# A change to a kernel

A Trainium2 kernel in Tile. Each change is traced through the code before it is run; then its result is given, and at the end why.

## The inputs

From the reference program:

~~~python
D_MODEL = 2048
BATCH = 1
SEQ = 256
DEPTH = 1
SSM_WIDTH = D_MODEL // 2
SSM_GROUP = 16
SSM_GROUPS = SSM_WIDTH // SSM_GROUP
SSM_STATE = 64
ATTN_WIDTH = D_MODEL - SSM_WIDTH
HEAD_DIM = 128
N_HEADS = ATTN_WIDTH // HEAD_DIM
DILATED_BRANCHES = ((128, 1), (512, 4), (2048, 16))
FFN_HIDDEN = ((8 * D_MODEL + 3 * 256 - 1) // (3 * 256)) * 256
IN_PROJ_WIDTH = SSM_WIDTH + 3 * ATTN_WIDTH
N_MOD = 6
DT_MIN = 1e-3
DT_MAX = 1e-1
NORM_EPS = 1e-6
MASK_VALUE = -1e30
DEPTH_2 = 2
GRID_W = 64
CTX_LEN = 256
ROPE_THETA = 10000.0
Q_BLOCK = 128
LN_EPS = 1e-6
RMS_EPS = 1e-6
A_HEADS = 8
A_Q_LORA = 768
A_KV_LORA = 512
A_NOPE = 128
A_ROPE = 64
A_V = 128
A_SCALE = (A_NOPE + A_ROPE) ** -0.5
B_HEADS = 8
B_KV_HEADS = 2
B_GROUP = B_HEADS // B_KV_HEADS
B_HEAD_DIM = 128
B_SCALE = B_HEAD_DIM ** -0.5
A_WIDTH = A_HEADS * A_V
B_WIDTH = B_HEADS * B_HEAD_DIM
ATTN_WIDTH_2 = A_WIDTH + B_WIDTH
C_EXPAND = 2
C_WIDTH = C_EXPAND * D_MODEL
C_GROUPS = 16
N_EVEN = (DEPTH_2 + 1) // 2
def setup_inputs(seed=0):
    out = dict(first_inputs(seed))
    for name, value in second_inputs(seed + 1).items():
        if name != "x":
            out[name + "_2"] = value
    return out
def setup_inputs(seed=0):
    import zlib
    import numpy as np
    out = dict(_drawn_inputs(seed))
    spreads = {}
    factors = {'norm1_w': 8.0,
     'ssm_a_re': 64.0,
     'ssm_a_im': 64.0,
     'ssm_log_dt': 64.0,
     'ssm_b_re': 64.0,
     'ssm_b_im': 64.0,
     'ssm_c_re': 64.0,
     'ssm_c_im': 64.0,
     'q_norm_w': 8.0,
     'k_norm_w': 8.0,
     'norm2_w': 8.0,
     'ctx_2': 8.0,
     'c_ctx_2': 5.682,
     'ada_b_2': 8.0,
     'ln_b_2': 4.135,
     'w_in_attn_2': 3.416,
     'wq_b_2': 8.0,
     'q_lora_norm_2': 8.0,
     'kv_lora_norm_2': 8.0,
     'wkv_b_2': 5.081,
     'q_norm_b_2': 24.734,
     'k_norm_b_2': 26.119,
     'w_out_attn_2': 3.517}
    for name, (base, spread) in spreads.items():
        noise = np.random.default_rng([zlib.crc32(name.encode()), seed]).standard_normal(out[name].shape)
        drawn = base * np.exp(spread * noise) if base else spread * noise
        out[name] = __import__('jax').numpy.asarray(drawn.astype(out[name].dtype))
    for name, factor in factors.items():
        out[name] = (out[name] * factor).astype(out[name].dtype)
    return out
~~~

## The kernel

This version passes the check below. Parts that the changes do not touch are left out, as marked.

~~~python
from contextlib import ExitStack
import concourse.bass as bass
import concourse.tile as tile
from concourse import mybir
from concourse._compat import with_exitstack
F32 = mybir.dt.float32
F32R = mybir.dt.float32r
I32 = mybir.dt.int32
AF = mybir.ActivationFunctionType
ALU = mybir.AluOpType
AX = mybir.AxisListType
PSUM = bass.MemoryType.PSUM
D = 2048
ND = D // 128
HID = 5632
EPS = 1e-6
ALPHA = 2.0 ** 0.5
# ... lines 18 to 24 stand in the diff
        self.hi_t = []
        self.lo_t = []
    def hi(self, k, t):
        return self.hi_t[k // self.per][:, k % self.per, t * 128:(t + 1) * 128]
    def lo(self, k, t):
        return self.lo_t[k // self.per][:, k % self.per, t * 128:(t + 1) * 128]
class Lane:
    def __init__(self, gen):
        self.gen = gen
        self.debt = 0.0
        self.marks = set()
        self.done = False
        self.hold = None
    def _next(self):
        try:
            r = next(self.gen)
        except StopIteration:
            self.done = True
            return
        if isinstance(r, str):
            self.marks.add(r)
        else:
            self.debt -= r
    def advance(self, amount):
        if self.done:
            return
# ... lines 51 to 62 left out
def kernel_body(ctx: ExitStack, tc: tile.TileContext, A, out, stop=None, dump=None):
    nc = tc.nc
    V, S, G, PE, SY = nc.vector, nc.scalar, nc.gpsimd, nc.tensor, nc.sync
    const = ctx.enter_context(tc.tile_pool(name="const", bufs=1))
    wp = ctx.enter_context(tc.tile_pool(name="wp", bufs=1))
    sl = ctx.enter_context(tc.tile_pool(name="sl", bufs=1))
# ... lines 69 to 71 left out
    NSLAB = 19 - T["raw"]
    NRAW = T["raw"]
    SIDE = T["side"]
# ... lines 75 to 78 left out
    def slab(shape, dt=F32):
        return sl.tile(shape, dt, name=uname("sl"), tag="sl", bufs=NSLAB)
# ... lines 81 to 87 left out
    def ps_mm():
        return pp.tile([128, 512], F32, name=uname("mm"), tag="mm", bufs=4)
# ... lines 90 to 92 left out
        return pp.tile([128, 512], F32, name=uname("at"), tag="at", bufs=2)
# ... lines 94 to 97 left out
    def mm(o, l, r, start, stop):
        PE.matmul(o, l, r, start=start, stop=stop)
# ... lines 100 to 110 left out
    S.activation(out=condT[:, 0:16], in_=pc0[:, 0:16], func=AF.Silu)
# ... lines 112 to 119 left out
        V.tensor_scalar(out=w, in0=src, scalar1=float(scale), scalar2=EPS, op0=ALU.mult, op1=ALU.add)
        V.tensor_scalar(out=yi, in0=w.bitcast(I32), scalar1=1, scalar2=None, op0=ALU.logical_shift_right)
        V.tensor_scalar(out=yi, in0=yi, scalar1=-1, scalar2=0x5F3759DF, op0=ALU.mult, op1=ALU.add)
        V.tensor_scalar(out=w, in0=w, scalar1=-0.5, scalar2=None, op0=ALU.mult)
# ... lines 124 to 134 left out
    def split(src, hi, lo):
        S.copy(hi, src)
        V.tensor_sub(lo, src, hi.bitcast(F32))
    def transposes(src, n, nt, evac):
        cpb = 512 // (nt * 128)
        for c0 in range(0, n, cpb):
# ... lines 141 to 152 left out
    def raw_tile(src, n):
        raw = wp.tile([128, 2, 512], F32, name=uname("raw"), tag="raw", bufs=NRAW)
        SY.dma_start(raw[:, :, 0:n], src.rearrange("(k p) n -> p k n", p=128))
        return raw
    def full_tile(src, n):
        tag = "wh" if count[0] % 2 else "wl"
        raw = wp.tile([128, 2, 512], F32, name=uname(tag), tag=tag, bufs=3)
        SY.dma_start(raw[:, :, 0:n], src.rearrange("(k p) n -> p k n", p=128))
        return raw
    def wtile(W, r, cols, n, ns=None):
        raw = wp.tile([128, 2, 512], F32, name=uname("raw"), tag="raw", bufs=NRAW)
        o = 0
        for c, m in cols:
            SY.dma_start(raw[:, :, o:o + m], W[r:r + 256, c:c + m].rearrange("(k p) n -> p k n", p=128))
            o += m
        if ns:
            wh, wl = ns([128, 2, 512], F32R), ns([128, 2, 512], F32R)
        else:
            wh = wp.tile([128, 2, 512], F32R, name=uname("wh"), tag="wh", bufs=3)
            wl = wp.tile([128, 2, 512], F32R, name=uname("wl"), tag="wl", bufs=3)
        split(raw[:, :, 0:n], wh[:, :, 0:n], wl[:, :, 0:n])
        return wh, wl
    def gemm_full(act, W, c0, n, nk):
        ps = [ps_mm() for _ in range(2)]
        for k2 in range(0, nk, 2):
            raw = full_tile(W[k2 * 128:(k2 + 2) * 128, c0:c0 + n], n)
            for kk in range(2):
                k = k2 + kk
                for t in range(2):
                    mm(ps[t][:, 0:n], act[k // 4][:, k % 4, t * 128:(t + 1) * 128], raw[:, kk, 0:n],
                       k == 0, k == nk - 1)
            tick()
        return ps
    def gemm(parts, W, r0, nk, c0, n, korder=None, stagger=0, ns=None, lead=0, between=None):
        ps = [ps_mm() for _ in parts]
        cols = c0 if isinstance(c0, list) else [(c0, n)]
        ks = korder or list(range(nk))
        held = []
        def products(k2, wh, wl, a, t, o):
            for k in (k2, k2 + 1):
                mm(o[:, 0:n], a.hi(k, t), wh[:, k % 2, 0:n], k == ks[0], False)
                mm(o[:, 0:n], a.hi(k, t), wl[:, k % 2, 0:n], False, False)
                mm(o[:, 0:n], a.lo(k, t), wh[:, k % 2, 0:n], False, k == ks[-1])
        for i, k2 in enumerate(ks[0::2]):
            extra = nk // 2 - stagger <= i < nk // 2 - 3 or i < lead - 3
            held.append((k2, *wtile(W, r0 + k2 * 128, cols, n, ns if extra else None)))
            if lead - 1 <= i < nk // 2 - stagger or i == nk // 2 - 1:
                for (a, t), o in zip(parts, ps):
                    for h in held:
                        products(*h, a, t, o)
                    if i == lead - 1 and t == 0:
                        between()
                held = []
            tick()
        return ps
    def ada_acc():
        return wp.tile([128, 1024], F32, name=uname("acc"), tag="acc", bufs=2)
    def ada_add(acc, raw, vec, kk, first=False):
        c = condT[:, vec + kk:vec + kk + 1]
        if first:
            V.tensor_scalar(out=acc, in0=raw, scalar1=c, scalar2=None, op0=ALU.mult)
        else:
            V.scalar_tensor_tensor(out=acc, in0=raw, scalar=c, in1=acc, op0=ALU.mult, op1=ALU.add)
    def ada_col(acc, n):
        b = ps_tp()
        for j in range(n):
            mm(b[:, j:j + 1], acc[:, j * 128:(j + 1) * 128], ones[:, 0:1], True, True)
# ... lines 220 to 228 left out
    def ada_gen(W, bc, col0, vecs, accs, row=False):
# ... lines 230 to 234 left out
        for kk in range(ND):
            raw = wp.tile([128, 2, 512], F32, name=uname("raw"), tag="raw", bufs=NRAW)
            rf = raw.rearrange("p k n -> p (k n)")
# ... lines 238 to 248 left out
    def ada_cols(accs, outs, add, mul=None):
        b = ps_tp()
        for j in range(2 * len(accs)):
            mm(b[32 * j:32 * j + 32], e0, accs[j // 2][:, (j % 2) * 512:(j % 2 + 1) * 512], True, True)
        cols = ada_turn(b, 512, 64 * len(accs))
        for i, (d, c0, bc) in enumerate(outs):
# ... lines 255 to 260 left out
    def ada_row(accs, dst):
        b = ps_tp()
        for j in range(4):
            mm(b[32 * j:32 * j + 32], e0, accs[j // 2][:, (j % 2) * 512:(j % 2 + 1) * 512], True, True)
# ... lines 265 to 268 left out
        for h in range(2):
            dst[h] = slab([128, 1024])
            SY.dma_start(dst[h], d[h:h + 1].rearrange("o j n -> o (j n)").to_broadcast([128, 1024]))
    def ada_quad(b, W, r, c0, n, last):
        m = 1024 // n
        raws = []
        for q in range(0, 4, m):
            raw = wp.tile([128, m, n], F32, name=uname("raw"), tag="raw", bufs=NRAW)
            SY.dma_start(raw, W[(r + q) * 128:(r + q + m) * 128, c0:c0 + n].rearrange("(k p) n -> p k n", p=128))
            raws.append(raw)
            yield 1.0
        for j in range(4):
            mm(b[32 * j:32 * j + 32, 0:n], cz[:, r + j], raws[j // m][:, j % m], r == 0, last)
    def ada_pe(W, i, chunks, dst, add, mul=None):
        for c in chunks:
            b = ps_mm()
            for r in range(0, ND, 4):
                yield from ada_quad(b, W, r, i * D + c * 512, 512, r == ND - 4)
            cols = ada_turn(b, 512, 128)
            o = dst[:, c * 4:c * 4 + 4]
            bc = i * ND + c * 4
# ... lines 290 to 293 left out
    def colt():
        return const.tile([128, ND], F32, name=uname("col"))
# ... lines 296 to 301 left out
    def ada_all():
        def cols(W, bc, i, v, dst, add):
            accs = [ada_acc() for _ in range(2)]
            yield from zipped(*(ada_gen(W, bc, i * D + h * 1024, [v], [accs[h]]) for h in range(2)))
            ada_cols(accs, [(dst, 8 * h, bc + i * ND + 8 * h) for h in range(2)], add)
# ... lines 307 to 311 left out
        def half(W, i, dst, add, mul):
            acc = ada_acc()
            yield from ada_gen(W, 0, i * D, [C_C], [acc])
            ada_cols([acc], [(dst, 0, i * ND)], add, mul)
        def cols1(i, dst, add, mul):
            return zipped(half(w_ada, i, dst, add, mul), ada_pe(w_ada, i, (2, 3), dst, add, mul))
# ... lines 318 to 324 left out
        for dsts, i, add in (((shl, shc), 0, 0.0), ((scl, scc), 1, 1.0)):
            for h in range(2):
                accs = [ada_acc() for _ in range(2)]
                yield from ada_gen(aw[0], 96, i * D + h * 1024, [C_C2, C_CC], accs)
                ada_cols(accs, [(d, 8 * h, 96 + i * ND + 8 * h) for d in dsts], add)
# ... lines 330 to 337 left out
    lanes["ada"] = Lane(ada_all())
    rate["ada"] = 0.0
    def add_split(act, src, ns):
        h = ns(src.shape, F32R)
        l = ns(src.shape, F32R)
        split(src, h, l)
        act.hi_t.append(h)
        act.lo_t.append(l)
    def modulated(xn, s_col, sh_col, ns=slab):
        act = Act(4)
        for c in range(0, ND, 4):
            modulate(act, xn, s_col, sh_col, ns, c)
        return act
    def modulated2(xn, s_col, sh_col, ns, dve):
        act = Act(4)
        for _ in range(4):
            act.hi_t.append(ns([128, 4, 256], F32R))
            act.lo_t.append(ns([128, 4, 256], F32R))
        def make(t):
            for g in range(4):
# ... lines 358 to 361 left out
                for c in range(4):
                    k = 4 * g + c
                    c_ = slice(c * 128, (c + 1) * 128)
# ... lines 365 to 369 left out
                                     scale=s_col[:, k:k + 1], bias=sh_col[:, k:k + 1])
                t_ = slice(t * 128, (t + 1) * 128)
                split(f.rearrange("p (c n) -> p c n", c=4), act.hi_t[g][:, :, t_], act.lo_t[g][:, :, t_])
        make(0)
        return act, lambda: make(1)
    def modulate(act, xn, s_col, sh_col, ns, k0):
        cur = {}
        def evac(b, c0, m):
            if c0 == 0:
                cur["f"] = slab([128, 4, 256])
            for c in range(m):
                k = k0 + c0 + c
                S.activation(out=cur["f"][:, c0 + c], in_=b[:, c], func=AF.Identity,
                             scale=s_col[:, k:k + 1], bias=sh_col[:, k:k + 1])
        transposes(lambda c, t: xn(k0 + c, t), 4, 2, evac)
        add_split(act, cur["f"], ns)
    b1 = ExitStack()
    sp = b1.enter_context(tc.tile_pool(name="sp", bufs=1))
    negd = sp.tile([128, 384], F32)
    cnt = sp.tile([128, 384], F32)
    maskb = sp.tile([128, 6], F32)
    cz = sp.tile([128, ND, 32], F32)
    V.memset(cz, 0.0)
    S.copy(cz[:, :, 0], condT[:, 0:16])
    def load_x(src, t, h):
        xt = slab([128, 1024])
        SY.dma_start(xt, src[0, t * 128:(t + 1) * 128, h * 1024:(h + 1) * 1024])
        return xt
    uT = []
    def ssm():
        big = sp.tile([32, 16, 128], F32, name=uname("ssm_h"), tag="ssm_h")
        pool32 = [big[:, i] for i in range(16)]
        s32 = pool32.pop
        are, aim = s32(), s32()
        SY.dma_start(are, A["ssm_a_re"][0].rearrange("(gg g2) n -> gg (g2 n)", g2=2))
        SY.dma_start(aim, A["ssm_a_im"][0].rearrange("(gg g2) n -> gg (g2 n)", g2=2))
        dtl = sp.tile([32, 2], F32, name=uname("dt"))
        SY.dma_start(dtl, A["ssm_log_dt"].rearrange("o (gg g2) -> (o gg) g2", g2=2))
        dt = sp.tile([32, 2], F32, name=uname("dt"))
        S.activation(out=dt, in_=dtl, func=AF.Exp)
        def tt(i0, i1, op, o=None):
            o = s32() if o is None else o
            V.tensor_tensor(out=o, in0=i0, in1=i1, op=op)
            return o
        def ts(i0, a, op0, b=None, op1=None, o=None):
            o = s32() if o is None else o
            if b is None:
                V.tensor_scalar(out=o, in0=i0, scalar1=a, scalar2=None, op0=op0)
            else:
                V.tensor_scalar(out=o, in0=i0, scalar1=a, scalar2=b, op0=op0, op1=op1)
            return o
        mag, ang = s32(), s32()
        for g in range(2):
            c = slice(64 * g, 64 * g + 64)
            V.tensor_scalar(out=mag[:, c], in0=are[:, c], scalar1=dt[:, g:g + 1], scalar2=None, op0=ALU.mult)
            V.tensor_scalar(out=ang[:, c], in0=aim[:, c], scalar1=dt[:, g:g + 1], scalar2=None, op0=ALU.mult)
        S.activation(out=mag, in_=mag, func=AF.Exp)
        trig = []
        BIG = 12582912.0
        for quarter in (0.25, 0.0):
# ... lines 430 to 440 left out
            trig.append(tt(r, mag, ALU.mult, o=r))
# ... lines 442 to 446 left out
        V.reciprocal(out=den, in_=den)
# ... lines 448 to 472 left out
        V.tensor_scalar(out=co[:, 1, 0], in0=co[:, 0, 1], scalar1=-1.0, scalar2=None, op0=ALU.mult)
# ... lines 474 to 476 left out
        def products(half):
            gs = slice(16 * half, 16 * half + 16)
            prt = [slab([128, 4, 256]) for _ in range(2)]
            pr = [prt[j // 4][:, j % 4] for j in range(8)]
            prs.append(pr)
            bre, bim = bb[:, half, 0], bb[:, half, 1]
# ... lines 483 to 497 left out
        def expand(half):
            ex = sp.tile([128, 2, 16, 128], F32, name=uname("ssm_h"), tag="ssm_h")
            for comp in range(2):
                e = ex[:, comp].rearrange("p k (j g c) -> p k j g c", j=4, g=2)
                for j in range(4):
                    for g in range(2):
                        S.activation(out=e[:, :, j, g], in_=prs[half][2 * j + comp].rearrange("p (g c) -> p g c", c=16),
                                     func=AF.Copy, scale=maskb[:, g:g + 1])
                yield 0.5
            ct = slab([128, 2, 4, 128])
            for comp in range(2):
                cx = w2([128, 4, 2, 64], "wb")
                for g in range(2):
                    S.activation(out=cx[:, :, g], in_=cn[:, comp, 4 * half:4 * half + 4], func=AF.Copy,
                                 scale=maskb[:, 2 + 2 * comp + g:3 + 2 * comp + g])
                b = ps_tp()
                for kk in range(4):
                    PE.transpose(b[:, kk * 128:(kk + 1) * 128], cx[:, kk].rearrange("p g n -> p (g n)"), ident)
# ... lines 516 to 518 left out
            V.tensor_tensor(out=cc[:, :, 16 * half:16 * half + 16], in0=c_[:, :, :, 0], in1=c_[:, :, :, 1], op=ALU.add)
            bt = sp.tile([128, 2, 16, 128], F32, name=uname("ssm_b"), tag="ssm_b", bufs=2)
            bls.append(bt)
# ... lines 522 to 529 left out
            for kk in range(4):
                for comp in range(2):
                    for i in range(4):
                        mm(b[32 * i:32 * i + 32, kk * 128:(kk + 1) * 128], ct[:, comp, kk, 32 * i:32 * i + 32],
# ... lines 534 to 543 left out
            V.tensor_tensor(out=dg, in0=ident[0:32, 0:32].unsqueeze(1).to_broadcast(shape),
                            in1=d32[:, half].rearrange("p k i -> p (k i)").unsqueeze(2).to_broadcast(shape), op=ALU.mult)
# ... lines 546 to 555 left out
            l2s.append(l2)
        def inputs(half, us, h):
            for comp in range(2):
                for q in range(2):
                    b = ps_at()
                    for g in range(8):
                        mm(b[:, g * 64:(g + 1) * 64], bls[half][:, comp, 8 * q + g], us[:, 8 * q + g], True, True)
                    copy = S.copy if q else V.tensor_copy
                    copy(h[:, comp, 16 * half + 8 * q:16 * half + 8 * q + 8, 1:65], b.rearrange("p (g n) -> p g n", n=64))
# ... lines 565 to 575 left out
        def powers():
# ... lines 577 to 580 left out
            for r in range(4):
                nxt = slab([128, 2, 32, 16])
# ... lines 583 to 590 left out
                for half in range(2):
                    o = l1[half].rearrange("p q k (r g c) -> p q k r g c", r=4, g=2)
                    for g in range(2):
                        S.activation(out=o[:, :, :, r, g], in_=cur[:, :, 16 * half:16 * half + 16], func=AF.Copy,
                                     scale=maskb[:, g:g + 1])
            l1s.extend(l1)
        def outputs(half, us, h):
            for ip in range(2):
                b = ps_at()
                for il in range(2):
                    for k in range(4):
                        g = 4 * k + 2 * ip + il
                        o = b[:, (il * 4 + k) * 64:(il * 4 + k + 1) * 64]
                        mm(o, l2s[half][:, g].rearrange("p r c -> p (r c)"), us[:, g], True, False)
                        for comp in range(2):
                            mm(o, l1s[half][:, comp, g], h[:, comp, 16 * half + g, 0:64], False, comp == 1)
                for il in range(2):
                    i = 2 * ip + il
                    for r in range(4):
                        copy = V.tensor_copy if r % 2 else S.copy
                        copy(uT[half][32 * i:32 * i + 32, :, r:256:4],
                             b[32 * r:32 * r + 32, il * 256:(il + 1) * 256].rearrange("p (k n) -> p k n", n=64))
                yield 1.0
        d32 = sp.tile([32, 2, 4, 4], F32, name="ssm_d")
        for i in range(4):
            V.tensor_copy(d32[:, :, :, i], colv[32 * i:32 * i + 32, C_D:C_D + 8].rearrange("p (h k) -> p h k", h=2))
        cc = slab([128, 2, 32, 16])
        l1s = []
        for half in range(2):
            yield from products(half)
            yield from expand(half)
        yield "prep"
        us = [slab([128, 16, 64]) for _ in range(2)]
        h = sp.tile([128, 2, 32, 65], F32, name=uname("ssm_h"), tag="ssm_h")
        G.memset(h[:, :, :, 0:1], 0.0)
        for half in range(2):
            for j in range(4):
                for i in range(4):
                    copy = V.tensor_copy if i % 2 else S.copy
                    copy(us[half][32 * j:32 * j + 32].rearrange("p (k i) n -> p i k n", i=4)[:, i],
                         uT[half][32 * i:32 * i + 32, :, 3 - j:256:4])
            yield 0.7
            yield from inputs(half, us[half], h)
        yield from zipped(scan(h), powers())
        for half in range(2):
            yield from outputs(half, us[half], h)
    w_in = A["w_in"][0]
    groups = T['groups']
    def ada_tiles(g, i, dst):
        k0, k1 = groups[g]
        n = 128 * (k1 - k0)
        m = 1024 // n
        acc = (w2([128, 512]) if i else ada_acc())[:, 0:n]
        c0 = i * D + k0 * 128
        for r in range(0, ND, m):
            raw = wp.tile([128, m, n], F32, name=uname("raw"), tag="raw", bufs=NRAW)
            SY.dma_start(raw, w_ada[r * 128:(r + m) * 128, c0:c0 + n].rearrange("(k p) n -> p k n", p=128))
            for kk in range(m):
                ada_add(acc, raw[:, kk], C_C, r + kk, r + kk == 0)
            yield
        b = ada_col(acc, k1 - k0)
        o = dst[:, k0:k1]
        V.tensor_tensor(out=o, in0=b[:, 0:k1 - k0], in1=bcol[:, i * ND + k0:i * ND + k1], op=ALU.add)
        if i == 1:
            V.scalar_tensor_tensor(out=o, in0=o, scalar=1.0, in1=colv[:, C_N1 + k0:C_N1 + k1],
                                   op0=ALU.add, op1=ALU.mult)
# ... lines 657 to 669 stand in the diff
            for n in range(2):
                h_products(ups[n], k2, n, 0, ND - 1)
                yield
    def qkv_tiles(n, g0, g1, bank):
        k0, k1 = groups[g0][0], groups[g1 - 1][1]
        o = [bank() for _ in range(2)]
        for k2 in range(k0, k1, 2):
            h_products(o, k2, n + 2, k0, k1 - 1)
            yield
        if g0 == 0:
            qkv[n] = slab([128, 2, 512])
        for t in range(2):
            d = qkv[n][:, t]
            if g0 == 0:
                S.copy(d, o[t])
            else:
                V.tensor_tensor(out=d, in0=o[t], in1=d, op=ALU.add)
    def in_tiles(g):
        yield from u_tiles(g)
        for n in SIDE[g]:
            yield from qkv_tiles(n, g, g + 1, ps_at)
    def turns(*gens):
        first, others = gens[0], list(gens[1:])
        for _ in first:
            for g in others:
# ... lines 695 to 699 left out
    xT = []
    xs = [[load_x(A["x"], t, h) for h in range(2)] for t in range(2)]
    first = zipped(ada_tiles(0, 0, sh1), ada_tiles(0, 1, sc1))
    ss = small([128, 2, 4], "ssx")
    for t in range(2):
        for h in range(2):
            for q in range(2):
                junk = junk_tile()
                S.activation(out=junk, in_=xs[t][h][:, q * 512:(q + 1) * 512], func=AF.Square,
                             accum_out=ss[:, t, 2 * h + q:2 * h + q + 1])
    s1 = small([128, 2], "s1")
    V.tensor_reduce(out=s1, in_=ss, axis=AX.X, op=ALU.add)
    r = rsqrt(s1, 1.0 / D, [128, 2])
    next(first)
    next(first)
    rd = w2([128, 2, 128], "wc")
    for t in range(2):
        S.activation(out=rd[:, t], in_=ident, func=AF.Copy, scale=r[:, t:t + 1])
    for c0 in range(0, ND, 2):
        b = ps_tp()
        for c in range(2):
            for t in range(2):
                o = (c * 2 + t) * 128
                k = c0 + c
                mm(b[:, o:o + 128], xs[t][k // 8][:, (k % 8) * 128:(k % 8 + 1) * 128], rd[:, t], True, True)
        if c0 % 4 == 0:
            xT.append(slab([128, 4, 256]))
        S.copy(xT[-1][:, c0 % 4:c0 % 4 + 2], b.rearrange("p (c n) -> p c n", c=2))
    for _ in first:
        pass
    bb = slab([128, 2, 2, 256])
    cn = slab([128, 2, 8, 64])
    def params():
# ... lines 733 to 749 left out
        PE.transpose(pcol[:, 0:128], rows[:, 0:128], ident)
        PE.transpose(pcol[:, 128:256], rows[:, 128:256], ident)
        S.copy(colv[:, C_N2:NCOL], pcol[:, C_N2:NCOL])
        S.copy(bcol[:, 96:192], pcol[:, 128:224])
        S.activation(out=condT[:, 16:48], in_=pcol[:, 16:48], func=AF.Silu)
        S.mul(qsc, pcol[:, C_QN:C_QN + 1], float(128.0 ** -0.5))
        SY.dma_start(maskb, A["k_mask"])
        for i, n in enumerate(("re", "im")):
            for half in range(2):
                SY.dma_start(bb[:, half, i].rearrange("p (g c) -> p g c", c=16),
                             A["ssm_b_" + n][0, 32 * half:32 * half + 32].rearrange("(gg g2) n c -> (g2 n) gg c", g2=2))
            SY.dma_start(cn[:, i], A["ssm_c_" + n][0].rearrange("(kk g) c n -> (g c) kk n", g=8))
            yield
        SY.dma_start(negd, A["k_negd"])
        SY.dma_start(cnt, A["k_cnt"])
    lanes["ssm"] = Lane(ssm())
    rate["ssm"] = 0.0
    lanes["ssm"].hold = "prep"
    ups = [[ps_mm() for _ in range(2)] for _ in range(2)]
    qkv = [None] * 6
    turns(ada_group(1), in_tiles(0), params())
    rate["ssm"] = T["ssm0"]
    rate["ada"] = T["ada0"]
    for g in range(2, len(groups)):
        turns(ada_group(g), in_tiles(g - 1))
    lanes["ssm"].until("prep")
    lanes["ssm"].hold = None
    rate["ssm"] = 0.0
    turns(in_tiles(len(groups) - 1))
    uT += [slab([128, 4, 256]) for _ in range(2)]
    yT = uT
    for nt in range(2):
        ust = [w2([128, 512]) for _ in range(2)]
        for t in range(2):
            S.copy(ust[t], ups[nt][t])
        def ev_u(b, c0, m):
            S.copy(uT[nt][:, c0:c0 + m], b)
        transposes(lambda c, t: ust[t][:, c * 128:(c + 1) * 128], 4, 2, ev_u)
# ... lines 788 to 793 stand in the diff
            tick()
    def normed(i, nt):
        src = qkv[2 * i + nt]
        col = (qsc, colv[:, C_KN:C_KN + 1])[i]
        for t in range(2):
            ss = small([128, 4], "ssh")
            for hd in range(4):
                junk = junk_tile()[:, 0:128]
                S.activation(out=junk, in_=src[:, t, hd * 128:(hd + 1) * 128], func=AF.Square,
                             accum_out=ss[:, hd:hd + 1])
            r = rsqrt(ss, 1.0 / 128, [128, 4], "rh")
            for hd in range(4):
                S.activation(out=src[:, t, hd * 128:(hd + 1) * 128], in_=src[:, t, hd * 128:(hd + 1) * 128],
                             func=AF.Copy, scale=r[:, hd:hd + 1])
        o = slab([128, 4, 256])
        def ev_qk(b, c0, m):
# ... lines 810 to 816 stand in the diff
        mm(b[:, 0:256], qt[:, 128:256], kt, True, True)
        mm(b[:, 256:384], qt[:, 0:128], kt[:, 0:128], True, True)
        s = w2([128, 384], "wb")
        V.scalar_tensor_tensor(out=s, in0=negd, scalar=float(2.0 ** -(hd + 1)), in1=b[:, 0:384],
                               op0=ALU.mult, op1=ALU.add)
        nm = small([128, 2], "nm2")
        V.tensor_reduce(out=nm[:, 0:1], in_=s[:, 0:256], axis=AX.X, op=ALU.max, negate=True)
        V.tensor_reduce(out=nm[:, 1:2], in_=s[:, 256:384], axis=AX.X, op=ALU.max, negate=True)
        ls = small([128, 2], "ls2")
        for j, c in ((0, slice(0, 256)), (1, slice(256, 384))):
            S.activation(out=s[:, c], in_=s[:, c], func=AF.Exp, bias=nm[:, j:j + 1])
            V.scalar_tensor_tensor(out=s[:, c], in0=s[:, c], scalar=1.0, in1=cnt[:, c],
                                   op0=ALU.mult, op1=ALU.mult, accum_out=ls[:, j:j + 1])
        rl = small([128, 2], "rl2")
        V.reciprocal(out=rl, in_=ls)
        for j, c in ((0, slice(0, 256)), (1, slice(256, 384))):
            S.activation(out=s[:, c], in_=s[:, c], func=AF.Copy, scale=rl[:, j:j + 1])
        return s
    def values(hd, s):
        vt = [qkv[4 + hd // 4][:, t, (hd % 4) * 128:(hd % 4 + 1) * 128] for t in range(2)]
        pb = ps_tp()
        PE.transpose(pb[:, 0:128], s[:, 256:384], ident)
        PE.transpose(pb[:, 128:256], s[:, 0:128], ident)
        PE.transpose(pb[:, 256:384], s[:, 128:256], ident)
        pT = w2([128, 384], "wc")
        S.copy(pT, pb[:, 0:384])
        ob = ps_tp()
# ... lines 844 to 851 stand in the diff
        rest(2 + nt)
        kT = normed(1, nt)
        rest(4 + nt)
        heads = range(4 * nt, 4 * nt + 4)
        s = scores(heads[0], qT, kT)
        for hd in heads:
            tick(T["hf"])
            nxt = scores(hd + 1, qT, kT) if hd != heads[-1] else None
            tick(T["hf"])
            values(hd, s)
            s = nxt
    w_out = A["w_out"][0]
    x = [slab([128, 1024]) for _ in range(4)]
# ... lines 865 to 871 stand in the diff
        dump("mixed0", x[0])
    lanes["ssm"].finish()
    rate["ada"] = T["ada2"]
    ysp, z = Act(4), Act(4)
    for i in range(2):
        S.activation(out=yT[i], in_=yT[i], func=AF.Gelu_apprx_tanh)
        add_split(ysp, yT[i], slab)
    if dump:
        dump("ygelu", yT[0].rearrange("p k n -> p (k n)"))
    for nt in range(2):
        ps = gemm([(ysp, 0), (ysp, 1)], A["ssm_w_glu"][0], 0, 8, nt * 512, 512)
        sg = [w2([128, 512]) for _ in range(2)]
        for t in range(2):
            S.activation(out=sg[t], in_=ps[t], func=AF.Sigmoid)
        zt = slab([128, 4, 256])
        def ev_z(b, c0, m):
            V.tensor_tensor(out=zt[:, c0:c0 + m], in0=b, in1=yT[nt][:, c0:c0 + m], op=ALU.mult)
        transposes(lambda c, t: sg[t][:, c * 128:(c + 1) * 128], 4, 2, ev_z)
        add_split(z, zt, slab)
    lanes["ada"].until("g1")
    ssq = [small([128, 4], "ssq") for _ in range(2)]
    xn = []
    for nt in range(4):
        ps = gemm([(z, 0), (z, 1)], w_out, 0, 8, nt * 512, 512, stagger=3 * (nt == 3))
        for t in range(2):
# ... lines 897 to 904 left out
            if nt == 3:
# ... lines 906 to 908 left out
                o = [slab([128, 1024]) for _ in range(2)]
# ... lines 910 to 915 left out
                xn.append(o)
    lanes["ada"].until("m2")
    lanes["ada"].debt = -T["db"][0]
    del lanes["ssm"]
# ... lines 920 to 930 left out
    def scaled(xv, t, r, sub, dst=None):
        o = dst or [slab([128, 1024]) for _ in range(2)]
        for nt in range(4):
# ... lines 934 to 936 left out
    def ln_apply(xv, stats, dst=None):
        o = []
        for t in range(2):
# ... lines 940 to 942 left out
            o.append(scaled(xv, t, r, mv[:, 0:1], dst and dst[t]))
        return o
    def bstats(xv):
        res = []
        for t in range(2):
# ... lines 948 to 950 left out
            res.append(s_)
        return res
    h2, rest2 = modulated2(lambda c, t: xn[t][c // 8][:, (c % 8) * 128:(c % 8 + 1) * 128], sc2, sh2, slab2, T['md'][0])
    def context(act):
        cx = [[load_x(A["ctx_2"], t, h) for h in range(2)] for t in range(2)]
        cv = lambda t, nt: cx[t][nt // 2][:, (nt % 2) * 512:(nt % 2 + 1) * 512]
        yield 2.0
        for t in range(2):
# ... lines 959 to 966 left out
            scaled(cv, t, r, mv[:, 0:1], cx[t])
            yield 1.5
        for c in range(0, ND, 4):
            modulate(act, lambda c, t: cx[t][c // 8][:, (c % 8) * 128:(c % 8 + 1) * 128], scc, shc, slab2, c)
            yield 3.0
    rate["ada"] = 0.5
    wg, wu, wd = A["w_ffn_gate"][0], A["w_ffn_up"][0], A["w_ffn_down"][0]
    base = 0
    for np_, parts in enumerate((6, 5)):
        gT = Act(4)
        for j in range(base, base + parts):
            ps = gemm([(h2, 0), (h2, 1)], wg, 0, ND, j * 512, 512, ns=slab2, lead=T['ld'][0] * (j == 0), between=rest2)
# ... lines 979 to 981 left out
            ps = gemm([(h2, 0), (h2, 1)], wu, 0, ND, j * 512, 512)
            for t in range(2):
                V.tensor_tensor(out=sg[t], in0=sg[t], in1=ps[t], op=ALU.mult)
            ns = slab2 if j - base < 4 else slab
            gh, gl_ = ns([128, 4, 256], F32R), ns([128, 4, 256], F32R)
            gT.hi_t.append(gh)
            gT.lo_t.append(gl_)
# ... lines 989 to 992 left out
        if np_ == 0:
            lanes["ada"].until("g2")
        last = np_ == 1
        if last:
            lanes["ada"].until("ml")
            hc = Act(4)
            lanes["cx"] = Lane(context(hc))
            rate["cx"] = T["cx"]
        st = [wk.tile([128, 4, 6], F32, name=uname("bst"), tag="bst", bufs=6) for _ in range(2)]
        for nt in range(4):
            ps = gemm([(gT, 0), (gT, 1)], wd, base * 512, parts * 4, nt * 512, 512)
            for t in range(2):
# ... lines 1005 to 1007 left out
                if last:
# ... lines 1009 to 1017 left out
    lanes["cx"].finish()
# ... lines 1019 to 1021 left out
    ckv = [slab([128, 2, 512]) for _ in range(2)]
    kvb = [slab([128, 2, 512]) for _ in range(2)]
    kpe = s2.tile([128, 4, 2, 64], F32, name="kpe")
    def keys(i, parts):
        ps = gemm(parts, wi, 0, ND, 768, 512)
        for t in range(2):
            S.copy(ckv[i][:, t], ps[t])
        ps = gemm(parts, wi, 0, ND, [(1280, 64), (2368, 256)], 320)
# ... lines 1030 to 1032 left out
        ps = gemm(parts, wi, 0, ND, 2624, 256)
# ... lines 1034 to 1038 left out
    qb = [slab([128, 1024]) for _ in range(2)]
    for nt in range(2):
        ps = gemm(two, wi, 0, ND, 1344 + nt * 512, 512)
        for t in range(2):
            S.copy(qb[t][:, nt * 512:(nt + 1) * 512], ps[t])
    cq = [slab([128, 768]) for _ in range(2)]
    for c0, n in ((0, 512), (512, 256)):
        ps = gemm(two, wi, 0, ND, c0, n)
# ... lines 1047 to 1062 left out
        V.tensor_tensor(out=t1, in0=x1, in1=si_, op=ALU.mult)
        V.tensor_tensor(out=t2, in0=x2, in1=si_, op=ALU.mult)
        V.tensor_tensor(out=x1, in0=x1, in1=co_, op=ALU.mult)
        V.tensor_tensor(out=x2, in0=x2, in1=co_, op=ALU.mult)
        V.tensor_tensor(out=x1, in0=x1, in1=t2, op=ALU.subtract)
        V.tensor_tensor(out=x2, in0=x2, in1=t1, op=ALU.add)
# ... lines 1069 to 1071 left out
        for i, c0 in enumerate(range(0, n, w)):
# ... lines 1073 to 1080 left out
        V.tensor_scalar(out=src, in0=src, scalar1=rsqrt(s1, 1.0 / n, [128, 1]), scalar2=None, op0=ALU.mult)
    def scaled_act(act, dst_h, dst_l, b, c, col):
        S.activation(out=dst_h, in_=b, func=AF.Copy, scale=col)
        V.scalar_tensor_tensor(out=dst_l, in0=b, scalar=col, in1=dst_h.bitcast(F32), op0=ALU.mult, op1=ALU.subtract)
# ... lines 1085 to 1097 left out
    def prep():
# ... lines 1099 to 1127 left out
    ym = Act(4)
    ymh, yml = [None] * 4, [None] * 4
    gaT = [None] * 4
    def gate(nt):
        ps = gemm(two, wi, 0, ND, 2880 + nt * 512, 512)
# ... lines 1133 to 1135 left out
        g = gaT[nt] = slab([128, 4, 256])
# ... lines 1137 to 1141 left out
        V.tensor_reduce(out=nm, in_=b, axis=AX.X, op=ALU.max)
        V.tensor_scalar(out=nm, in0=nm, scalar1=-float(scale), scalar2=None, op0=ALU.mult)
        p = w2([128, 512], tag)
        ls = small([128, 1], "ls")
        S.activation(out=p, in_=b, func=AF.Exp, scale=float(scale), bias=nm, accum_out=ls)
        V.reciprocal(out=ls, in_=ls)
        V.tensor_scalar(out=p, in0=p, scalar1=ls, scalar2=None, op0=ALU.mult)
        return p
    def weighted(hd, ps_, vt):
        if hd % 4 == 0:
            ymh[hd // 4] = slab2([128, 4, 256], F32R)
            yml[hd // 4] = slab2([128, 4, 256], F32R)
        pT = []
        for t in range(2):
# ... lines 1156 to 1158 left out
            pT.append(w2([128, 512], "wc"))
            S.copy(pT[t], pb)
        ob = ps_tp()
        for t in range(2):
            for k in range(4):
                mm(ob[:, t * 128:(t + 1) * 128], vt(k), pT[t][:, k * 128:(k + 1) * 128], k == 0, k == 3)
        yf = w2([128, 256])
        V.tensor_tensor(out=yf, in0=ob[:, 0:256], in1=gaT[hd // 4][:, hd % 4], op=ALU.mult)
        split(yf, ymh[hd // 4][:, hd % 4], yml[hd // 4][:, hd % 4])
    pending = []
    def flush():
        if pending:
            hd, p, vt = pending.pop(0)
            weighted(hd, p, vt)
    ckT, cqT = Act(2), Act(4)
    def latent():
        for i in range(2):
            ckT.hi_t.append(slab2([128, 2, 512], F32R))
            ckT.lo_t.append(slab2([128, 2, 512], F32R))
        def ev_ck(b, c0, m):
            scaled_act(ckT, ckT.hi_t[c0 // 2][:, c0 % 2], ckT.lo_t[c0 // 2][:, c0 % 2], b[:, 0], c0,
                       colv[:, C_KL + c0:C_KL + c0 + 1])
        transposes(lambda c, t: ckv[t // 2][:, t % 2, c * 128:(c + 1) * 128], 4, 4, ev_ck)
        for i, n in ((0, 4), (1, 2)):
            cqT.hi_t.append(slab2([128, n, 256], F32R))
            cqT.lo_t.append(slab2([128, n, 256], F32R))
        def ev_cq(b, c0, m):
            for c in range(m):
                k = c0 + c
                scaled_act(cqT, cqT.hi_t[k // 4][:, k % 4], cqT.lo_t[k // 4][:, k % 4], b[:, c], k,
# ... lines 1189 to 1200 left out
    def latent_kv(nt):
        ps = gemm(tok4, wkv, 0, 4, nt * 512, 512)
        knT[nt] = slab2([128, 2, 512])
        stg = [w2([128, 2, 256]) for _ in range(2)]
        for t in range(4):
            p4 = ps[t].rearrange("p (h two e) -> p h two e", h=2, two=2)
            S.copy(va[t][:, 2 * nt:2 * nt + 2], p4[:, :, 1])
            S.copy(stg[t // 2][:, t % 2].rearrange("p (h e) -> p h e", h=2), p4[:, :, 0])
        def ev_kn(b, c0, m):
            S.copy(knT[nt][:, c0:c0 + m], b)
        transposes(lambda c, t: stg[t // 2][:, t % 2, c * 128:(c + 1) * 128], 2, 4, ev_kn)
    def latent_q(nt):
        ps = gemm(tok2, wq, 0, 6, nt * 384, 384)
        stg = []
        for t in range(2):
# ... lines 1216 to 1221 left out
            stg.append(s_)
# ... lines 1223 to 1229 left out
        transposes(lambda c, t: stg[t][:, c * 128:(c + 1) * 128], 3, 2, ev_qn)
    def heads_b():
        for hd in range(8):
            p, g = [], hd // 4
            for t in range(2):
                b = ps_at()
                mm(b, qbT[g][:, hd % 4, t * 128:(t + 1) * 128], kbT[:, g], True, True)
                p.append(probs(b, B_SCALE, "wb" if hd % 2 else "wd"))
                yield 1.0
            flush()
            pending.append((8 + hd, p, lambda k, g=g: kvb[k // 2][:, k % 2, 256 + 128 * g:384 + 128 * g]))
            yield 1.0
    def heads_a(nt):
        p = [[], []]
        for t in range(2):
            q_ = slice(t * 128, (t + 1) * 128)
            b = [ps_at() for _ in range(2)]
            for i in range(2):
                mm(b[i], qnT[nt // 2][:, 2 * (nt % 2) + i, q_], knT[nt][:, i], True, False)
            for i in range(2):
                r_ = slice(64 * i, 64 * i + 64)
                mm(b[i], qpT[r_, nt, q_], kpT[r_], False, True)
# ... lines 1252 to 1255 left out
            for i in range(2):
                p[i].append(probs(b[i], A_SCALE, "wb" if i else "wd"))
            yield 1.0
        pending.extend((2 * nt + i, p[i], lambda k, i=i: va[k][:, 2 * nt + i]) for i in range(2))
    lanes["at"] = Lane(prep())
    rate["at"] = T["prep"]
# ... lines 1262 to 1265 left out
    rate["at"] = T["hb"]
# ... lines 1267 to 1269 left out
    va = [slab([128, 8, 128]) for _ in range(4)]
    for nt in range(4):
# ... lines 1272 to 1274 left out
    lanes["ada"].hold = None
    qpT = slab2([128, 4, 256])
    rate["at"] = T["ha"]
    for nt in range(4):
# ... lines 1279 to 1285 left out
    def norm_rows(i):
        res = []
        for src in (A["ln_g_2"], A["ln_b_2"]):
            r = [slab([128, 1024]) for _ in range(2)]
            for h in range(2):
                SY.dma_start(r[h], src[i:i + 1, h * 1024:(h + 1) * 1024].to_broadcast([128, 1024]))
            res.append(r)
        return res
    def residual(ps, nt, t, grow, stats, scale=ALPHA):
        tmp = w2([128, 512], "wb")
        V.tensor_tensor(out=tmp, in0=ps[t], in1=rq(grow, nt), op=ALU.mult)
# ... lines 1297 to 1302 left out
    def post_norm(t, stats, rows_, after=None):
        lg, lb = rows_
        mv = small([128, 2], "mv")
        V.bn_aggr(out=mv, in_=stats[t])
        r = rsqrt(mv[:, 1:2], 1.0, [128, 1])
        sm = small([128, 4], "sm")
        for nt in range(4):
            v = xq(t, nt)
            V.scalar_tensor_tensor(out=v, in0=v, scalar=mv[:, 0:1], in1=rq(lg, nt), op0=ALU.subtract, op1=ALU.mult)
        for nt in range(4):
# ... lines 1313 to 1318 left out
    def ln_sums(t, sm):
        m = small([128, 2], "lnm")
        V.tensor_reduce(out=m[:, 0:1], in_=sm, axis=AX.X, op=ALU.add)
        V.tensor_scalar(out=m[:, 0:1], in0=m[:, 0:1], scalar1=-1.0 / D, scalar2=None, op0=ALU.mult)
        sq = small([128, 4], "lnq")
        for nt in range(4):
# ... lines 1325 to 1327 left out
        V.tensor_reduce(out=v, in_=sq, axis=AX.X, op=ALU.add)
        r = rsqrt(v, 1.0 / D, [128, 1])
        V.tensor_tensor(out=m[:, 1:2], in0=m[:, 0:1], in1=r, op=ALU.mult)
        o = [slab([128, 1024]) for _ in range(2)]
        for nt in range(4):
# ... lines 1333 to 1335 left out
    ym.hi_t, ym.lo_t = ymh, yml
    lanes["ada"].until("gl")
# ... lines 1338 to 1340 left out
    for nt in range(4):
        if nt == 3:
            lanes["ada"].until("mf")
            lanes["ada"].hold = "mf"
        ps = gemm([(ym, 0), (ym, 1)], A["w_out_attn_2"][0], 0, ND, nt * 512, 512,
                  korder=list(range(8, 16)) + list(range(8)), stagger=T["stg"][0] * (nt == 3), ns=slab2)
# ... lines 1347 to 1352 left out
    V.bn_aggr(out=mv, in_=bst1)
    xn.append(scaled(xq, 1, rsqrt(mv[:, 1:2], 1.0, [128, 1]), mv[:, 0:1]))
    lanes["ada"].hold = None
    lanes["ada"].debt = -T["db"][1]
# ... lines 1357 to 1362 left out
    hf_, restf = modulated2(lambda c, t: xn[t][c // 8][:, (c % 8) * 128:(c % 8 + 1) * 128], scf, shf, slab2, T['md'][1])
    dfh, dfl = slab2([128, 4, 256], F32R), slab([128, 4, 256], F32R)
    for i in range(2):
        tab = w2([128, 2, 256], "wc")
        SY.dma_start(tab, A["k_dft"][:, i])
        split(tab, dfh[:, 2 * i:2 * i + 2], dfl[:, 2 * i:2 * i + 2])
# ... lines 1369 to 1377 left out
    for half in range(2):
        if half:
            lanes["ada"].finish()
# ... lines 1381 to 1383 left out
        yf_ = Act(4)
        for nt in range(4):
            col = half * 2048 + nt * 512
            ps = gemm(two, wf, 0, ND, col, 512, ns=slab2, lead=T['ld'][1] * (half == nt == 0), between=restf)
            uh = [wk.tile([128, 512], F32R, name=uname("wa"), tag="wa", bufs=BUFS["wa"]) for _ in range(2)]
            ul = [wk.tile([128, 512], F32R, name=uname("wc"), tag="wc", bufs=BUFS["wc"]) for _ in range(2)]
            for t in range(2):
                split(ps[t], uh[t], ul[t])
            ps = gemm(two, wf, 0, ND, 4096 + col, 512)
# ... lines 1393 to 1395 left out
            ath, atl = slab([128, 2, 512], F32R), slab([128, 2, 512], F32R)
            for dc in range(2):
                b = ps_at()
                for grp in range(2):
                    o = b[:, grp * 256:(grp + 1) * 256]
                    c_ = slice(grp * 256 + dc * 128, grp * 256 + dc * 128 + 128)
                    for t in range(2):
                        mm(o, uh[t][:, c_], dfh[:, t], t == 0, False)
                        mm(o, uh[t][:, c_], dfl[:, t], False, False)
                        mm(o, ul[t][:, c_], dfh[:, t], False, t == 1)
                b2_ = b.rearrange("p (g n) -> p g n", g=2)
                for n0, n1, o0, o1 in ((0, 129, 0, 258), (129, 256, 258, 512)):
                    h, l = (a[:, dc, o0:o1].rearrange("p (g n) -> p g n", g=2) for a in (ath, atl))
                    split(b2_[:, :, n0:n1], h, l)
            gate_t = []
            for c0 in range(0, 4, 2):
# ... lines 1412 to 1416 left out
                gate_t.append(b.rearrange("p (m n) -> p m n", m=2))
            b, b128 = ps_at(), ps_at()
            for o, i, c_ in ((b[:, 0:258], 0, slice(0, 258)), (b[:, 258:512], 1, slice(258, 512))):
                for dc in range(2):
                    h, l = (a[:, 2 + dc, i * 128:(i + 1) * 128] for a in (dfh, dfl))
                    mm(o, h, ath[:, dc, c_], dc == 0, False)
                    mm(o, l, ath[:, dc, c_], False, False)
                    mm(o, h, atl[:, dc, c_], False, dc == 1)
            for dc in range(2):
                mm(b128[0:1, 0:258], alt, ath[:, dc, 0:258], dc == 0, False)
                mm(b128[0:1, 0:258], alt, atl[:, dc, 0:258], False, dc == 1)
# ... lines 1428 to 1430 left out
            yy = slab([128, 4, 256])
# ... lines 1432 to 1443 left out
        last = half == 1
        if last:
            rows1 = norm_rows(1)
            st = [wk.tile([128, 4, 6], F32, name=uname("bst"), tag="bst", bufs=6) for _ in range(2)]
        else:
            part = [slab([128, 2, 512]) for _ in range(4)]
        for nt in range(4):
            ps = gemm([(yf_, 0), (yf_, 1)], wof, half * 2048, ND, nt * 512, 512,
                      stagger=T["stg"][1] * (last and nt == 3), ns=slab2)
            for t in range(2):
                if not last:
                    S.copy(part[nt][:, t], ps[t])
                    continue
# ... lines 1457 to 1460 left out
_INS = ["x", "c", "w_ada", "b_ada", "norm1_w", "w_in", "ssm_a_re", "ssm_a_im", "ssm_log_dt", "ssm_b_re",
        "ssm_b_im", "ssm_c_re", "ssm_c_im", "ssm_d", "ssm_w_glu", "q_norm_w", "k_norm_w", "w_out", "norm2_w",
# ... lines 1463 to 1521 left out
~~~

## The check

Each version is built for the chip and then run in the instruction-level simulator with its race detector on. The run must end, and the outputs must be finite and agree with the reference within bounds. A version can fail by a data race, a semaphore race, a deadlock, NaN or inf, wrong values, a read of memory that it has not written, or a refusal by the build. The simulator fills memory that was never written with NaN and refuses most reads of bytes that still belong to an earlier tile. Tile gives a tile its slot at its first write; tiles of one tag take their slots in the order in which the code first writes them, while other ready work may be reordered; a deadlock over slots is found when the kernel is built.

## Change 1, to the kernel above

~~~diff
--- before.py
+++ after.py
@@ -18,7 +18,7 @@
 A_SCALE = 192.0 ** -0.5
 B_SCALE = 128.0 ** -0.5
 TWO_PI = 6.283185307179586
-T = dict(groups=((0, 2), (2, 6), (6, 10), (10, 14), (14, 16)), db=(0, 6), hf=0.5, raw=5, sl=14, side=[[0, 1, 2, 3], [0, 1, 2, 3], [0, 1, 2], [0, 1, 2], []], ada0=0.0, ada=1.8, ssm0=0.6, ssm=5, md=(2, 2), ld=(3, 3), stg=(7, 7), r1=(0, 0), ada2=0.2, prep=1.6, hb=0.75, ha=1.5, cx=0.6)
+T = dict(xs=(), rs=1, groups=((0, 2), (2, 6), (6, 10), (10, 14), (14, 16)), db=(0, 6), hf=0.5, raw=5, sl=14, side=[[0, 1, 2, 3], [0, 1, 2, 3], [0, 1, 2], [0, 1, 2], []], ada0=0.0, ada=1.8, ssm0=0.6, ssm=5, md=(2, 2), ld=(3, 3), stg=(7, 7), r1=(0, 0), ada2=0.2, prep=1.6, hb=0.75, ha=1.5, cx=0.6)
 class Act:
     def __init__(self, per):
         self.per = per
@@ -657,13 +657,36 @@
             for k in range(k0, k1):
                 S.activation(out=xT[k // 4][:, k % 4], in_=xT[k // 4][:, k % 4], func=AF.Identity,
                              scale=sc1[:, k:k + 1], bias=sh1[:, k:k + 1])
+            if g in T['xs']:
+                x_split(k0, k1)
     def ada_group(g):
         return zipped(ada_tiles(g, 0, sh1), ada_tiles(g, 1, sc1))
     def h_products(o, k2, n, first, last):
-        raw = full_tile(w_in[k2 * 128:(k2 + 2) * 128, n * 512:(n + 1) * 512], 512)
+        if k2 not in xh:
+            raw = full_tile(w_in[k2 * 128:(k2 + 2) * 128, n * 512:(n + 1) * 512], 512)
+            for k in (k2, k2 + 1):
+                for t in range(2):
+                    mm(o[t], xT[k // 4][:, k % 4, t * 128:(t + 1) * 128], raw[:, k % 2], k == first, k == last)
+            return
+        wh, wl = wtile(w_in, k2 * 128, [(n * 512, 512)], 512)
         for k in (k2, k2 + 1):
             for t in range(2):
-                mm(o[t], xT[k // 4][:, k % 4, t * 128:(t + 1) * 128], raw[:, k % 2], k == first, k == last)
+                h, l = (a[:, k % 2, t * 128:(t + 1) * 128] for a in (xh[k2], xl[k2]))
+                mm(o[t], h, wh[:, k % 2], k == first, False)
+                mm(o[t], h, wl[:, k % 2], False, False)
+                mm(o[t], l, wh[:, k % 2], False, k == last)
+    xh, xl = {}, {}
+    def x_split(k0, k1):
+        for k in range(k0, k1, 4):
+            k = k // 4 * 4
+            if k in xh or k + 2 in xh:
+                continue
+            f = xT[k // 4]
+            h = slab([128, 4, 256], F32R)
+            S.copy(h, f)
+            V.tensor_sub(f.bitcast(F32R), f, h.bitcast(F32))
+            for c in (0, 2):
+                xh[k + c], xl[k + c] = h[:, c:c + 2], f[:, c:c + 2].bitcast(F32R)
     def u_tiles(g):
         k0, k1 = groups[g]
         for k2 in range(k0, k1, 2):
@@ -788,6 +811,8 @@
     rate["ada"] = T["ada"]
     rate["ssm"] = T["ssm"]
     lanes["ssm"].advance(0.01)
+    if T['rs']:
+        x_split(0, ND)
     def rest(n):
         done = sum(n in SIDE[g] for g in range(len(groups)))
         for _ in qkv_tiles(n, done, len(groups), ps_mm):
@@ -810,7 +835,7 @@
             S.activation(out=o[:, c0:c0 + m], in_=b, func=AF.Copy, scale=col)
         transposes(lambda c, t: src[:, t, c * 128:(c + 1) * 128], 4, 2, ev_qk)
         return o
-    ya = []
+    yas = Act(4)
     def scores(hd, qT, kT):
         qt, kt = qT[:, hd % 4], kT[:, hd % 4]
         b = ps_tp()
@@ -844,8 +869,9 @@
         mm(ob[:, 0:256], vt[0], pT[:, 0:256], True, False)
         mm(ob[:, 128:256], vt[1], pT[:, 256:384], False, True)
         if hd % 4 == 0:
-            ya.append(slab([128, 4, 256]))
-        S.copy(ya[-1][:, hd % 4], ob[:, 0:256])
+            yas.hi_t.append(slab([128, 4, 256], F32R))
+            yas.lo_t.append(slab([128, 4, 256], F32R))
+        split(ob[:, 0:256], yas.hi_t[-1][:, hd % 4], yas.lo_t[-1][:, hd % 4])
     for nt in range(2):
         rest(nt)
         qT = normed(0, nt)
@@ -865,7 +891,7 @@
     xq = lambda t, nt: x[nt][:, t * 512:(t + 1) * 512]
     rq = lambda g, nt: g[nt // 2][:, (nt % 2) * 512:(nt % 2 + 1) * 512]
     for nt in range(4):
-        ps = gemm_full(ya, w_out[1024:2048], nt * 512, 512, 8)
+        ps = gemm([(yas, 0), (yas, 1)], w_out, 1024, 8, nt * 512, 512)
         for t in range(2):
             S.copy(xq(t, nt), ps[t])
     if dump:
~~~

### Trace

1. The diff, hunk by hunk.
   - `T` gains `xs=()` and `rs=1`. `raw` stays 5.
   - After the in-place modulation of `xT`, a conditional `x_split(k0, k1)` is added. `h_products` gains a split branch that uses `wtile` (tags raw, wh, wl) and three products per k and t. `x_split` is new: one tag "sl" tile of 4 KiB per partition for each group of four k, plus an in-place low part in `xT`.
   - After `lanes["ssm"].advance(0.01)`, `x_split(0, ND)` runs.
   - `ya` becomes `yas = Act(4)`. `values` writes one hi and one lo "sl" tile per four heads.
   - The output projection calls `gemm` instead of `gemm_full`, on the same mm banks.

2. Are `xh` and `xl` bound before use? `h_products` closes over them, and the dictionaries are assigned at the same function level, before `turns(ada_group(1), in_tiles(0), params())`. With `xs=()` they stay empty during all of `in_tiles`, so that phase takes the old branch. The name question closes on those lines.

3. Keys: `x_split(0, 16)` visits k = 0, 4, 8, 12. For k = 0 it sets `xh[0]` and `xh[2]`; for k = 12 it sets `xh[12]` and `xh[14]`. `h_products` is called with even k2, so `xh[k2]` exists for each. For k2 = 6, k = 7, the index is `xh[6][:, 1]`, which is `h[:, 3]` of the tile for k = 4. That is column 7 and is right.

4. Values: `S.copy(h, f)` rounds, then `V.tensor_sub(f.bitcast(F32R), f, h.bitcast(F32))` writes the remainder over f, element on element. The operands are SBUF and VectorE may write SBUF. Does anything later want the full `xT`? `rest` goes through `h_products`, which now finds every k2 in `xh`; `u_tiles` has already run. No printed later read wants the old value.

5. Accumulation flags for `rest(0)`: n = 0 is in SIDE[0] to SIDE[3], so done = 4 and k0, k1 = 14, 16. At k = 14 the first product into `o[t]` has start true, and at k = 15 the last has stop true. The two o's are separate tiles and so separate banks. The Trainium skill's PSUM page says that the first matmul with the flag clears the bits of its bank and the rest add. This holds here.

6. Who holds the "sl" slots when `x_split(0, ND)` runs? NSLAB = 19 - 5 = 14, and `slab` uses `bufs=NSLAB`.
   - `xT`: `xT.append(slab([128, 4, 256]))` at c0 = 0, 4, 8, 12 gives 4.
   - `qkv`: SIDE[0] = [0, 1, 2, 3], with `qkv[n] = slab([128, 2, 512])` at g0 == 0, gives 4. All are read by later `rest` and `normed` calls.
   - `uT += [slab(...) for _ in range(2)]` gives 2, filled by `ev_u` and kept until the Gelu.
   
   The certain subtotal is 10, leaving 4.

7. Does the ssm lane hold more? `cc = slab([128, 2, 32, 16])` is 1024 floats per partition, filled in `expand` before the "prep" mark. Its reader would be `powers`, whose first lines (577 to 580) are left out; `cur` there has the slicing `cur[:, :, 16 * half:16 * half + 16]`, the shape of `cc`. That makes 11 if so. The `us` pair is first written after "prep". `advance(0.01)` precedes the split, though its body is left out; a resumed generator writes `us[0]` before its `yield 0.7`. That makes 12 if it resumes. The tiles `xs`, `bb`, `cn` and `prs` have had their last printed reads by then.

8. `x_split` now requests four tiles, written in code order: h for k = 0, 4, 8, 12. From 12 held, the totals are 13, 14, then 15 and 16. From 11 held, the fourth is the fifteenth. Could a holder release early?
   - The low part is stored in `xT`'s own bytes, so those 4 remain live until the last low product.
   - `rest(4)` and `rest(5)` start with done = 0 and go over k2 = 0 to 14, reading every `xh` and `xl`. They come after the splits in the code.
   - `qkv[0]` is released only after `normed(0, 0)`, which follows `rest(0)`; that reads `xh[14]`, the last h tile.
   
   So the h tile for k = 12 waits for a slot whose release follows reads of that same tile. This is a cycle over slots.

9. Correction to the reliance on the unseen lines in 7: suppose `cc` were dead and `us` not yet written. Then 10 + 4 = 14 fits exactly. The next slot request is then at the latest `o = slab([128, 4, 256])` in `normed(0, 0)`. Its first evacuation writes o, while `transposes` for two chunks per bank still has the second bank to read from `src = qkv[0]`. The four h tiles, `xT`, `qkv` and `uT` are all live: 15 wanted. The ssm lane, at rate 5, also takes `us`, which `outputs` reads at the end, so `us` adds more. The shortage occurs on every reading of the omitted lines.

10. Does the old version fit this count? There it is 10 + `cc` + `us` 2 = 13, plus `qT` = 14 while `qkv[0]` is still read. That is exactly NSLAB, which agrees with a passing kernel and shows no room for four more tiles held across the phase.

11. The `yas` tiles: `values` for hd = 0 takes 2 slots where one was used, so by hd = 4 there are 4 against 2. This adds to the same pressure. `split(ob[:, 0:256], hi, lo)` has ScalarE and VectorE each reading one PSUM input, which is legal.

12. The projection: `gemm` with r0 = 1024, nk = 8, lead = 0, stagger = 0. `i == lead - 1` is never true, so `between()` is not called. `a.hi(k, t)` for k = 7 takes `hi_t[1][:, 3]`. W rows are 1024 + k2 * 128, up to 2048. These are in bounds.

13. Weighing: indices, flags and names all close. The slot count does not: 14 slots against 15 or 16 live tiles at `x_split`, or at latest in the first `normed`. Each release depends on work behind the blocked first write. The forecast is a deadlock over the "sl" tag, found when the kernel is built, before any value can be compared.

Verdict before the run: it deadlocks (chance of passing: 5 in 100).

### Result

The version deadlocked.

~~~text
DeadlockException: Deadlock detected!
Tile sl_274_1378 (needed by I-1379, InstTensorCopy from kernel.py::686) is waiting for a slot of tag 'sl' of pool 'sl' (bufs=14); all of that tag's slots are held by sl_126_590, sl_259_1318, sl_260_1319, sl_269_1352, sl_272_1372, sl_273_1375, sl_37_177, sl_40_190, sl_43_203, sl_46_216, sl_74_320, sl_79_336, sl_84_352, sl_89_368.
Tile wh_366_1776 (needed by I-1778, InstTensorCopy from kernel.py::136) is waiting for a slot of tag 'wh' of pool 'wp' (bufs=3); all of that tag's slots are held by wh_279_1388, wh_315_1583, wh_354_1727.
Tile raw_435_2041 (needed by I-2042, InstDMACopy from kernel.py::238) is waiting for a slot of tag 'raw' of pool 'wp' (bufs=5); all of that tag's slots are held by raw_365_1774, raw_377_1823, raw_389_1872, raw_409_1945, raw_432_2023.
If the tiles on a line above must be live at the same time, raise bufs= for their tag or give some of them another tag.
  line 1544, in kernel: with _tile.TileContext(nc) as tc:
~~~

## Trying a fix

Steps 6 to 8 found this fault. The "sl" line has 14 holders: likely four `xT`, four `qkv`, two `uT`, `cc`, `us[0]` and the first two `h` tiles. `sl_274`, the third `h`, waits at `S.copy(h, f)`. The repair tried here splits pairs in short-lived tiles; `yas` likewise waits until after the heads.

~~~diff
--- before.py
+++ after.py
@@ -670,22 +670,16 @@
             return
         wh, wl = wtile(w_in, k2 * 128, [(n * 512, 512)], 512)
+        hp = w2([128, 2, 256]).bitcast(F32R)
+        lp = w2([128, 2, 256], "wc").bitcast(F32R)
+        split(xT[k2 // 4][:, k2 % 4:k2 % 4 + 2], hp, lp)
         for k in (k2, k2 + 1):
             for t in range(2):
-                h, l = (a[:, k % 2, t * 128:(t + 1) * 128] for a in (xh[k2], xl[k2]))
+                h, l = (a[:, k % 2, t * 128:(t + 1) * 128] for a in (hp, lp))
                 mm(o[t], h, wh[:, k % 2], k == first, False)
                 mm(o[t], h, wl[:, k % 2], False, False)
                 mm(o[t], l, wh[:, k % 2], False, k == last)
-    xh, xl = {}, {}
+    xh = set()
     def x_split(k0, k1):
-        for k in range(k0, k1, 4):
-            k = k // 4 * 4
-            if k in xh or k + 2 in xh:
-                continue
-            f = xT[k // 4]
-            h = slab([128, 4, 256], F32R)
-            S.copy(h, f)
-            V.tensor_sub(f.bitcast(F32R), f, h.bitcast(F32))
-            for c in (0, 2):
-                xh[k + c], xl[k + c] = h[:, c:c + 2], f[:, c:c + 2].bitcast(F32R)
+        xh.update(range(k0, k1, 2))
     def u_tiles(g):
         k0, k1 = groups[g]
@@ -836,5 +830,5 @@
         transposes(lambda c, t: src[:, t, c * 128:(c + 1) * 128], 4, 2, ev_qk)
         return o
-    yas = Act(4)
+    ya, yas = [], Act(4)
     def scores(hd, qT, kT):
         qt, kt = qT[:, hd % 4], kT[:, hd % 4]
@@ -870,7 +864,6 @@
         mm(ob[:, 128:256], vt[1], pT[:, 256:384], False, True)
         if hd % 4 == 0:
-            yas.hi_t.append(slab([128, 4, 256], F32R))
-            yas.lo_t.append(slab([128, 4, 256], F32R))
-        split(ob[:, 0:256], yas.hi_t[-1][:, hd % 4], yas.lo_t[-1][:, hd % 4])
+            ya.append(slab([128, 4, 256]))
+        S.copy(ya[-1][:, hd % 4], ob[:, 0:256])
     for nt in range(2):
         rest(nt)
@@ -891,4 +884,6 @@
     xq = lambda t, nt: x[nt][:, t * 512:(t + 1) * 512]
     rq = lambda g, nt: g[nt // 2][:, (nt % 2) * 512:(nt % 2 + 1) * 512]
+    for y in ya:
+        add_split(yas, y, slab)
     for nt in range(4):
         ps = gemm([(yas, 0), (yas, 1)], w_out, 1024, 8, nt * 512, 512)
~~~

No `h` tile takes an "sl" slot now, and the attention heads hold as many slots as before the change. The four `yas` tiles come once `xT` and `qkv` are dead: with `uT` and the four `x` tiles that is 10, plus what the lanes hold. The new risk is a left-out holder of the work tags behind `w2`, or their space; each call needs only one tile of either tag, so a pass is likely. Chance of passing: 84 in 100.

The patched version passed the check.

The run confirms that the deadlock over "sl" is gone; the patched version was not run on a chip. The patch cures the fault for the check by splitting each pair of k in short-lived `w2` tiles. It gives up the split made once: `h_products` now repeats it for every n. It also gives up the direct split into `yas`, a hunk that no run tested alone. That the `w2` tags had room was a guess at left-out lines.

## Why change 1 failed

The deciding rule comes from the check's slot rule and from the message: tiles of a tag that must be live together have to fit its `bufs`, and a release that comes only behind the readers of the waiting tile, or of a tile of the tag first written after it, cannot help. Before the change, `h_products` multiplied `xT` itself by the weights from `full_tile`, so the `rest` phase asked for no slot of "sl" to hold a split.

On a chip. The build stops while the instructions are being ordered, so no program exists and nothing reaches a chip.

The trace in hindsight. Steps 6 to 8 decided it. One statement in step 8 is false: "So the h tile for k = 12 waits for a slot". With 12 held, only two splits fit, so the tile for k = 8 is the first to wait; step 8's own totals of 15 and 16 already showed this. Step 7 left `cc` and the resumed lane open because lines were omitted; the list of holders likely settles both. Step 9's fallback was not needed, and its sentence "The shortage occurs on every reading of the omitted lines" does not follow: the remaining transposes of `qkv[0]` do not read `o`, so they may run ahead of the waiting first write, if a "tp" bank is free, and release a slot. A wish for a fifteenth slot is a deadlock only where no holder can be released without the waiting tile; the same holds for the "at latest in the first `normed`" of step 13. The extra `yas` slots of step 11 were never reached by the failing build, and the patched version asks for them only after the heads, so no run shows whether they alone would have been fatal.

To carry over. When a change adds long-lived tiles to a shared tag, list the live holders at the first new write, including those a resumed lane takes just before it, and ask whether enough of them can be released without waiting for the new tiles or their readers.
